# Causal mask of the attention scores moved from TensorE matmuls to a VectorE add ahead of the row maximum

A Trainium2 kernel in raw Bass, reviewed for correctness before it was run.

## The reference

~~~python
import jax, jax.numpy as jnp
from jax import lax
import numpy as np
D_MODEL = 1024
BATCH = 1
SEQ = 512
DEPTH = 2
EPS = 1e-6
NEG_INF = -1e30
FORCE = 1e4
HEAD_DIM = 64
D_MIX = D_MODEL
GDN_HEADS = D_MIX // 4 // HEAD_DIM
GDN_WIDTH = GDN_HEADS * HEAD_DIM
GDN_CONV = 4
GDN_CHUNK = 64
NSA_HEADS = D_MIX // 2 // HEAD_DIM
NSA_WIDTH = NSA_HEADS * HEAD_DIM
NSA_KV_HEADS = 2
NSA_GROUP = NSA_HEADS // NSA_KV_HEADS
NSA_KV_WIDTH = NSA_KV_HEADS * HEAD_DIM
CMP_STRIDE = 16
CMP_LEN = 2 * CMP_STRIDE
SLC_BLOCK = 64
N_SELECT = 16
WINDOW = 512
Q_BLOCK = 128
CONV_WIDTH = D_MIX - GDN_WIDTH - NSA_WIDTH
CONV_GROUPS = 4
CONV_K = 3
ROPE_THETA = 500000.0
ROT_DIM = HEAD_DIM // 4
D_FF = ((8 * D_MODEL + 3 * 256 - 1) // (3 * 256)) * 256
IN_SIZES = (GDN_WIDTH, GDN_WIDTH, GDN_WIDTH, GDN_WIDTH, GDN_HEADS, GDN_HEADS,
            NSA_WIDTH, NSA_KV_WIDTH, NSA_KV_WIDTH, NSA_KV_WIDTH, NSA_KV_WIDTH, NSA_KV_WIDTH, NSA_KV_WIDTH,
            3 * NSA_HEADS, CONV_WIDTH, CONV_WIDTH, CONV_WIDTH)
D_IN = sum(IN_SIZES)
kernel_name = "hymba_style_gdn_nsa_shortconv_trunk"
def rms_norm(x, gain):
    xf = x.astype(jnp.float32)
    y = xf * lax.rsqrt(jnp.mean(xf * xf, axis=-1, keepdims=True) + EPS)
    return (y * gain.astype(jnp.float32)).astype(x.dtype)
def l2_norm(x):
    return x * lax.rsqrt(jnp.sum(x * x, axis=-1, keepdims=True) + EPS)
def causal_depthwise_conv(x, w):
    k = w.shape[0]
    return lax.conv_general_dilated(x, w[:, None, :].astype(x.dtype), window_strides=(1,),
                                    padding=[(k - 1, 0)], dimension_numbers=("NWC", "WIO", "NWC"),
                                    feature_group_count=x.shape[-1])
def rope_tables(positions):
    inv = jnp.float32(ROPE_THETA) ** (-jnp.arange(0, ROT_DIM, 2, dtype=jnp.float32) / ROT_DIM)
    ang = positions.astype(jnp.float32)[..., None] * inv
    return jnp.cos(ang), jnp.sin(ang)
def apply_partial_rope(x, cos, sin):
    extra = x.ndim - 3
    shp = cos.shape[:2] + (1,) * extra + cos.shape[-1:]
    c, s = cos.reshape(shp), sin.reshape(shp)
    half = ROT_DIM // 2
    x1 = x[..., :half].astype(jnp.float32)
    x2 = x[..., half:ROT_DIM].astype(jnp.float32)
    rot = jnp.concatenate([x1 * c - x2 * s, x2 * c + x1 * s], axis=-1).astype(x.dtype)
    return jnp.concatenate([rot, x[..., ROT_DIM:]], axis=-1)
def masked_softmax(scores, mask):
    s = jnp.where(mask, scores.astype(jnp.float32), NEG_INF)
    return jnp.where(mask, jax.nn.softmax(s, axis=-1), 0.0)
def gated_delta_rule(q, k, v, g, beta):
    b, T, h, dk = q.shape
    dv = v.shape[-1]
    n = T // GDN_CHUNK
    q = l2_norm(q.astype(jnp.float32)) * (dk ** -0.5)
    k = l2_norm(k.astype(jnp.float32))
    v = v.astype(jnp.float32)
    def chunks(t):
        return t.reshape(b, n, GDN_CHUNK, h, t.shape[-1]).transpose(0, 3, 1, 2, 4)
    qc, kc, vc = chunks(q), chunks(k), chunks(v)
    gc = g.astype(jnp.float32).reshape(b, n, GDN_CHUNK, h).transpose(0, 3, 1, 2)
    bc = beta.astype(jnp.float32).reshape(b, n, GDN_CHUNK, h).transpose(0, 3, 1, 2)
    gcum = jnp.cumsum(gc, axis=-1)
    tril = jnp.tril(jnp.ones((GDN_CHUNK, GDN_CHUNK), dtype=bool))
    strict = jnp.tril(jnp.ones((GDN_CHUNK, GDN_CHUNK), dtype=bool), -1)
    diff = gcum[..., :, None] - gcum[..., None, :]
    decay = jnp.where(tril, jnp.exp(jnp.where(tril, diff, 0.0)), 0.0)
    kb = kc * bc[..., None]
    a = jnp.where(strict, jnp.einsum("bhncd,bhnsd->bhncs", kb, kc) * decay, 0.0)
    ia = a + jnp.eye(GDN_CHUNK, dtype=jnp.float32)
    rhs = jnp.concatenate([vc * bc[..., None], kb * jnp.exp(gcum)[..., None]], axis=-1)
    sol = lax.linalg.triangular_solve(ia, rhs, left_side=True, lower=True, unit_diagonal=True)
    u, w = sol[..., :dv], sol[..., dv:]
    qk = jnp.where(tril, jnp.einsum("bhncd,bhnsd->bhncs", qc, kc) * decay, 0.0)
    q_dec = qc * jnp.exp(gcum)[..., None]
    k_dec = kc * jnp.exp(gcum[..., -1:] - gcum)[..., None]
    g_last = jnp.exp(gcum[..., -1])
    def step(state, xs):
        u_i, w_i, qd_i, kd_i, qk_i, gl_i = xs
        v_new = u_i - w_i @ state
        o_i = qd_i @ state + qk_i @ v_new
        state = state * gl_i[..., None, None] + jnp.einsum("bhck,bhcv->bhkv", kd_i, v_new)
        return state, o_i
    xs = tuple(jnp.moveaxis(t, 2, 0) for t in (u, w, q_dec, k_dec, qk, g_last))
    s0 = jnp.zeros((b, h, dk, dv), jnp.float32)
    _, o = lax.scan(step, s0, xs)
    return o.transpose(1, 0, 3, 2, 4).reshape(b, T, h, dv)
def compress_blocks(t, pe, w1, w2):
    b, T, g, d = t.shape
    nb = T // CMP_STRIDE
    blk = t.reshape(b, nb, CMP_STRIDE, g, d)
    win = jnp.concatenate([blk[:, :-1], blk[:, 1:]], axis=2) + pe[:, None, :].astype(t.dtype)
    flat = win.transpose(0, 1, 3, 2, 4).reshape(b, nb - 1, g, CMP_LEN * d)
    return jax.nn.gelu(flat @ w1) @ w2
def nsa_attention(q, k_cmp, v_cmp, k_slc, v_slc, k_win, v_win, gate_logits, cos, sin,
                  q_gain, k_gain, cmp_pe, cmp_w1, cmp_w2):
    b, T = q.shape[:2]
    G, R, dh = NSA_KV_HEADS, NSA_GROUP, HEAD_DIM
    kv = lambda t: t.reshape(b, T, G, dh)
    qn = rms_norm(q.reshape(b, T, G, R, dh), q_gain)
    qr = apply_partial_rope(qn, cos, sin)
    kc = rms_norm(compress_blocks(kv(k_cmp), cmp_pe[0], cmp_w1[0], cmp_w2[0]), k_gain[0])
    vc = compress_blocks(kv(v_cmp), cmp_pe[1], cmp_w1[1], cmp_w2[1])
    ks = apply_partial_rope(rms_norm(kv(k_slc), k_gain[1]), cos, sin)
    kw = apply_partial_rope(rms_norm(kv(k_win), k_gain[2]), cos, sin)
    nslc = T // SLC_BLOCK
    n_sel = min(N_SELECT, nslc)
    ks_blk = ks.reshape(b, nslc, SLC_BLOCK, G, dh).transpose(0, 3, 1, 2, 4)
    vs_blk = kv(v_slc).reshape(b, nslc, SLC_BLOCK, G, dh).transpose(0, 3, 1, 2, 4)
    pad = ((0, 0), (WINDOW, 0), (0, 0), (0, 0))
    kw_pad, vw_pad = jnp.pad(kw, pad), jnp.pad(kv(v_win), pad)
    gates = jax.nn.sigmoid(gate_logits.astype(jnp.float32)).reshape(b, T, G, R, 3)
    nc = kc.shape[1]
    cmp_end = jnp.arange(nc) * CMP_STRIDE + CMP_LEN - 1
    ratio = SLC_BLOCK // CMP_STRIDE
    frac = jnp.minimum(CMP_LEN, SLC_BLOCK - CMP_STRIDE * jnp.arange(ratio)).astype(jnp.float32) / CMP_LEN
    scale = dh ** -0.5
    b_ix = jnp.arange(b)[:, None, None, None]
    g_ix = jnp.arange(G)[None, :, None, None]
    def block(i):
        s = i * Q_BLOCK
        tq = s + jnp.arange(Q_BLOCK)
        q_n = lax.dynamic_slice_in_dim(qn, s, Q_BLOCK, 1)
        q_r = lax.dynamic_slice_in_dim(qr, s, Q_BLOCK, 1)
        gt = lax.dynamic_slice_in_dim(gates, s, Q_BLOCK, 1)
        cmask = cmp_end[None, :] <= tq[:, None]
        p_c = masked_softmax(jnp.einsum("bqgrd,bcgd->bgrqc", q_n, kc) * scale, cmask)
        o_c = jnp.einsum("bgrqc,bcgd->bqgrd", p_c.astype(vc.dtype), vc)
        imp = jnp.pad(p_c.sum(axis=2), ((0, 0), (0, 0), (0, 0), (0, 1))).reshape(b, G, Q_BLOCK, nslc, ratio)
        own, spill = imp @ frac, imp @ (1.0 - frac)
        slc = own + jnp.pad(spill[..., :-1], ((0, 0), (0, 0), (0, 0), (1, 0)))
        cur = (tq // SLC_BLOCK)[:, None]
        j = jnp.arange(nslc)[None, :]
        forced = (j == 0) | (j == cur) | (j == cur - 1)
        score = jnp.where(forced, FORCE, jnp.where(j <= cur, slc, -FORCE))
        _, idx = lax.top_k(score, n_sel)
        k_g = ks_blk[b_ix, g_ix, idx].reshape(b, G, Q_BLOCK, n_sel * SLC_BLOCK, dh)
        v_g = vs_blk[b_ix, g_ix, idx].reshape(b, G, Q_BLOCK, n_sel * SLC_BLOCK, dh)
        kpos = (idx[..., None] * SLC_BLOCK + jnp.arange(SLC_BLOCK)).reshape(b, G, Q_BLOCK, -1)
        smask = (kpos <= tq[:, None])[:, :, None]
        p_s = masked_softmax(jnp.einsum("bqgrd,bgqkd->bgrqk", q_r, k_g) * scale, smask)
        o_s = jnp.einsum("bgrqk,bgqkd->bqgrd", p_s.astype(v_g.dtype), v_g)
        kb = lax.dynamic_slice_in_dim(kw_pad, s, Q_BLOCK + WINDOW, 1)
        vb = lax.dynamic_slice_in_dim(vw_pad, s, Q_BLOCK + WINDOW, 1)
        kpos_w = s - WINDOW + jnp.arange(Q_BLOCK + WINDOW)
        dist = tq[:, None] - kpos_w[None, :]
        wmask = (dist >= 0) & (dist < WINDOW) & (kpos_w >= 0)[None, :]
        p_w = masked_softmax(jnp.einsum("bqgrd,bkgd->bgrqk", q_r, kb) * scale, wmask)
        o_w = jnp.einsum("bgrqk,bkgd->bqgrd", p_w.astype(vb.dtype), vb)
        return (gt[..., 0:1] * o_c + gt[..., 1:2] * o_s + gt[..., 2:3] * o_w).astype(q.dtype)
    out = lax.map(block, jnp.arange(T // Q_BLOCK))
    return out.transpose(1, 0, 2, 3, 4, 5).reshape(b, T, NSA_WIDTH)
def setup_inputs(seed: int = 0) -> dict:
    key = jax.random.key(seed)
    ks = jax.random.split(key, 20)
    f32 = jnp.float32
    nrm = lambda k, shp, sc: jax.random.normal(k, shp, f32) * sc
    gain = lambda k, shp: 1.0 + 0.02 * jax.random.normal(k, shp, f32)
    dt = jnp.exp(jax.random.uniform(ks[5], (DEPTH, GDN_HEADS), f32) * (jnp.log(0.1) - jnp.log(0.001)) + jnp.log(0.001))
    return {
        "x": nrm(ks[0], (BATCH, SEQ, D_MODEL), 1.0),
        "positions": jnp.tile(jnp.arange(SEQ, dtype=jnp.int32)[None, :], (BATCH, 1)),
        "attn_norm": gain(ks[1], (DEPTH, D_MODEL)),
        "w_in": nrm(ks[2], (DEPTH, D_MODEL, D_IN), D_MODEL ** -0.5),
        "gdn_conv_w": nrm(ks[3], (DEPTH, GDN_CONV, 3 * GDN_WIDTH), GDN_CONV ** -0.5),
        "gdn_a_log": jnp.log(jax.random.uniform(ks[4], (DEPTH, GDN_HEADS), f32, 1.0, 16.0)),
        "gdn_dt_bias": dt + jnp.log(-jnp.expm1(-dt)),
        "gdn_norm": gain(ks[6], (DEPTH, HEAD_DIM)),
        "nsa_q_norm": gain(ks[7], (DEPTH, HEAD_DIM)),
        "nsa_k_norm": gain(ks[8], (DEPTH, 3, HEAD_DIM)),
        "nsa_cmp_pe": nrm(ks[9], (DEPTH, 2, CMP_LEN, HEAD_DIM), 0.1),
        "nsa_cmp_w1": nrm(ks[10], (DEPTH, 2, CMP_LEN * HEAD_DIM, HEAD_DIM), (CMP_LEN * HEAD_DIM) ** -0.5),
        "nsa_cmp_w2": nrm(ks[11], (DEPTH, 2, HEAD_DIM, HEAD_DIM), HEAD_DIM ** -0.5),
        "conv_w": nrm(ks[12], (DEPTH, CONV_K, CONV_WIDTH), CONV_K ** -0.5),
        "w_out": nrm(ks[13], (DEPTH, D_MIX, D_MODEL), D_MIX ** -0.5),
        "ffn_norm": gain(ks[14], (DEPTH, D_MODEL)),
        "w_gate_up": nrm(ks[15], (DEPTH, D_MODEL, 2 * D_FF), D_MODEL ** -0.5),
        "w_down": nrm(ks[16], (DEPTH, D_FF, D_MODEL), D_FF ** -0.5),
    }
def reference(x, positions, attn_norm, w_in, gdn_conv_w, gdn_a_log, gdn_dt_bias, gdn_norm,
              nsa_q_norm, nsa_k_norm, nsa_cmp_pe, nsa_cmp_w1, nsa_cmp_w2, conv_w, w_out,
              ffn_norm, w_gate_up, w_down):
    b, T, _ = x.shape
    cos, sin = rope_tables(positions)
    split_at = [int(v) for v in np.cumsum(IN_SIZES)[:-1]]
    for l in range(DEPTH):
        h = rms_norm(x, attn_norm[l])
        proj = h @ w_in[l]
        (gq, gk, gv, gz, gb, ga, nq, kcmp, vcmp, kslc, vslc, kwin, vwin, ngate,
         cb, cc, cx) = jnp.split(proj, split_at, axis=-1)
        qkv = jax.nn.silu(causal_depthwise_conv(jnp.concatenate([gq, gk, gv], axis=-1), gdn_conv_w[l]))
        hq, hk, hv = jnp.split(qkv, 3, axis=-1)
        heads = lambda t: t.reshape(b, T, GDN_HEADS, HEAD_DIM)
        g = -jnp.exp(gdn_a_log[l].astype(jnp.float32)) * jax.nn.softplus(
            ga.astype(jnp.float32) + gdn_dt_bias[l].astype(jnp.float32))
        beta = jax.nn.sigmoid(gb.astype(jnp.float32))
        o_gdn = gated_delta_rule(heads(hq), heads(hk), heads(hv), g, beta)
        o_gdn = (rms_norm(o_gdn, gdn_norm[l]) * jax.nn.silu(heads(gz).astype(jnp.float32)))
        o_gdn = o_gdn.reshape(b, T, GDN_WIDTH).astype(x.dtype)
        o_nsa = nsa_attention(nq, kcmp, vcmp, kslc, vslc, kwin, vwin, ngate, cos, sin,
                              nsa_q_norm[l], nsa_k_norm[l], nsa_cmp_pe[l], nsa_cmp_w1[l], nsa_cmp_w2[l])
        o_conv = cb * causal_depthwise_conv(cc * cx, conv_w[l])
        mix = jnp.concatenate([o_gdn, o_nsa.astype(x.dtype), o_conv.astype(x.dtype)], axis=-1)
        x = x + mix @ w_out[l]
        h2 = rms_norm(x, ffn_norm[l])
        gate, up = jnp.split(h2 @ w_gate_up[l], 2, axis=-1)
        x = x + (jax.nn.silu(gate) * up) @ w_down[l]
    return x
_drawn_inputs = setup_inputs
def setup_inputs(seed=0):
    import zlib
    import numpy as np
    out = dict(_drawn_inputs(seed))
    spreads = {}
    factors = {'gdn_norm': 6.793, 'nsa_q_norm': 8.0, 'nsa_k_norm': 8.0, 'ffn_norm': 2.808}
    for name, (base, spread) in spreads.items():
        noise = np.random.default_rng([zlib.crc32(name.encode()), seed]).standard_normal(out[name].shape)
        drawn = base * np.exp(spread * noise) if base else spread * noise
        out[name] = __import__('jax').numpy.asarray(drawn.astype(out[name].dtype))
    for name, factor in factors.items():
        out[name] = (out[name] * factor).astype(out[name].dtype)
    return out
~~~

## The kernel before

This version passed the check below.

Parts that the change does not touch are left out, as marked.

~~~python
from collections import namedtuple
from contextlib import ExitStack
import numpy as np
import concourse.bass as bass
from concourse import mybir
F32 = mybir.dt.float32
F32R = mybir.dt.float32r
BF16 = mybir.dt.bfloat16
I32 = mybir.dt.int32
ALU = mybir.AluOpType
ACT = mybir.ActivationFunctionType
AX = mybir.AxisListType.X
P = 128
EPS = 1e-6
NEG = -1e30
HEAD = 64
CMP_STRIDE, CMP_LEN = 16, 32
ROPE_THETA = 500000.0
ROT = HEAD // 4
HALF = ROT // 2
SLOT = 288
N_PARAMS = 16
N_PLAIN = 3
N_TSLOTS = 5
T_ORDER = ("T1", "T2", "T4", "T3")
T_READY = (2, 3, 3, 4)
LAG_TRANSPOSE, LAG_PV = 3, 6
N_SLOTS = 24
CMP_SLOTS = (8, 9)
RECUR_SLOTS = (3, 6, 10, 12)
EVACUATE_FIRST = (3, 5, 14)
OG_SLOT = 13
OUT_SLOTS = (22, 23)
RSQRT_SEED = 1597463007.0
Params = namedtuple("Params", "an fn cw scw alog dtb gng qg kg pe_c w2c")
class Semaphores(dict):
    def __init__(self, nc, ctx):
        self.nc, self.ctx = nc, ctx
    def __missing__(self, name):
        self[name] = self.ctx.enter_context(self.nc.semaphore(name))
# ... lines 41 to 43 left out
PER_LAYER = {
# ... lines 45 to 66 left out
def trunk(nc, A, out):
    T, D = A["x"].shape[1:]
    DEPTH = A["w_in"].shape[0]
    DFF = A["w_down"].shape[1]
    NT, KD = T // P, D // P
    GH, NH, NG = D // 4 // HEAD, D // 2 // HEAD, 2
    GW, NW, KW = GH * HEAD, NH * HEAD, NG * HEAD
    NC = T // CMP_STRIDE - 1
    NW1 = NC + 2
    FT = DFF // P // 2
    assert (T, D, GH, NH) == (512, 1024, 4, 8) and FT * 2 * P == DFF
    o = np.cumsum([0, GW, GW, GW, GW, GH, GH, NW] + [KW] * 6 + [3 * NH, GW, GW, GW]).tolist()
    GQ, GK, GV, GZ, GB, GA, NQ, KC, VC, KS, VS, KWN, VWN, NGT, CB, CC, CX = o[:17]
    ZG = GA + GH - GZ
    CHUNKS = [("gq", GQ, 256, "C"), ("gk", GK, 256, "C"), ("gv", GV, 256, "C"), ("zg", GZ, ZG + 3 * NH, "T"),
# ... lines 82 to 85 left out
    N_IN = len(CHUNKS)
    N_OUT = 2 * (D // 512)
    OUT_KS = ((2, 3, 6, 7), (0, 1, 4, 5))
    OUT_BANKS = ((2, 3, 0, 1), (4, 5, 6, 7))
    DOWN = [(0, 4), (4, 4), (8, FT - 8)]
    PER_HALF = FT + 2 * len(DOWN)
    FFN0 = N_IN + N_OUT
    N_CHUNKS = FFN0 + 2 * PER_HALF
# ... lines 94 to 106 left out
    PAIR = (((0, 0, 0), (0, 0, 1), (0, 0, 2)), ((1, 0, 0), (1, 0, 1), (1, 0, 2)),
# ... lines 108 to 110 left out
    PAIR_MM = (0, 0, 0, 0, 2, 1, 1, 1)
    PAIR_TILES = ((), (), (), (), (0, 1), (), (2,), (3,))
    GROUPS = [(c, g, "dve" if CHUNKS[c][0] in ("gq", "gk", "gv", "cx", "cb") else "act")
              for c in range(N_IN) if CHUNKS[c][3] != "B"
              for g in range({"C": 2, "T": NT, "A": len(PAIR)}[CHUNKS[c][3]])]
    IN_BANKS = 3
# ... lines 117 to 126 left out
    BANK_USERS = [e for n, (_, g, e) in enumerate(GROUPS) for _ in (PAIR_TILES[g] if paired(n) else (0,))]
    BANKS = [b % IN_BANKS for b in range(len(BANK_USERS) - 2)] + [1, 0]
# ... lines 129 to 135 left out
    with ExitStack() as ctx:
        def sb(name, shape, dt=F32):
            return ctx.enter_context(nc.sbuf_tensor(name, shape, dt))
        ctx.enter_context(nc.allow_non_contiguous_dma(reason="small transposed parameter loads"))
        S = Semaphores(nc, ctx)
# ... lines 141 to 165 left out
        spare = under.enter_context(nc.sbuf_tensor("spare", [P, KD * T], F32))
# ... lines 167 to 170 left out
        idle_w = under.enter_context(nc.sbuf_tensor("idle_w", [P, 4, KD * SLOT], F32))
# ... lines 172 to 175 left out
        ahi = ffn.enter_context(nc.sbuf_tensor("aT_hi", [P, FT, T], F32R))
        alo = ffn.enter_context(nc.sbuf_tensor("aT_lo", [P, FT, T], F32R))
        ft = ffn.enter_context(nc.sbuf_tensor("ffn_tmp", [P, 2, T], F32))
        shi = ffn.enter_context(nc.sbuf_tensor("sT_hi", [P, KD, T], F32R))
        slo = ffn.enter_context(nc.sbuf_tensor("sT_lo", [P, KD, T], F32R))
        t_ring = ffn.enter_context(nc.sbuf_tensor("t_ring", [P, N_TSLOTS - 1, 2, T], F32R))
# ... lines 182 to 184 left out
        t_last = under.enter_context(nc.sbuf_tensor("t_last", [P, 2, T], F32R))
        under.close()
        pbuf = sb("pbuf", [P, 2432])
        ps = ctx.enter_context(nc.psum_tensor("ps", [P, 8, 512], F32))
# ... lines 189 to 207 left out
        L = at(6144, NT * GH, P)
        XW = T + CMP_LEN
# ... lines 210 to 214 left out
        TD, TDT = at(11264, NT * GH, P), at(13312, NT * GH, P)
# ... lines 216 to 243 left out
        MIX_LO = [0, 5, 1, 2, 3, 4, 6, 7]
        d_in = nc.dram_tensor("diag_in", [4, 16, 32, 32], F32).ap()
        d_out = nc.dram_tensor("diag_out", [2, 4, 16, 32, 32], F32).ap()
# ... lines 247 to 272 left out
        def rsqrt(chain, y, v, t):
            V = nc.vector
# ... lines 275 to 289 left out
        def input_hi(act, ks, l):
            for k in ks:
                act.wait_ge(*S.at("hps", k + 1, l))
                nc.scalar.activation(hhi[:, k, :], ps[:, 4 + k % 4, :], ACT.Copy, scale=prm[l].an[:, k:k + 1]
                                     ).then_inc(S["hhi"], 1)
        def input_lo(dve, ks, l):
            for k in ks:
                dve.wait_ge(*S.at("hhi", k + 1, l))
                nc.vector.scalar_tensor_tensor(out=hlo[:, k, :], in0=ps[:, 4 + k % 4, :], scalar=prm[l].an[:, k:k + 1],
                                               in1=hhi[:, k, :].bitcast(F32), op0=ALU.mult, op1=ALU.subtract
                                               ).then_inc(S["hlo"], 1)
        def input_block(t, k):
            return nc.tensor.transpose(ps[:, 4 + k % 4, t * P:(t + 1) * P], x[:, t, k * P:(k + 1) * P], ident[:])
# ... lines 303 to 404 left out
        A_QUARTERS = {"A11": (0, 0), "A12": (4, 0), "A22": (4, 1)}
        S_QUARTERS = {"S2": (0, 0), "S3": (0, 1), "S4": (4, 0), "S1": (4, 1)}
        S_PARTS = ((0, 0), (4, 1), (0, 1), (4, 0))
# ... lines 408 to 422 left out
        def slot_of(k):
            v, s = divmod(k, 3)
            return v // 2, v % 2, s
        def tiles_of(s):
            return ((0, 1), (2,), (3,))[s]
        def bank_of(k):
# ... lines 429 to 444 left out
        HOP_STEP = 3 * 26 + 2
        HOPS = 5
# ... lines 447 to 458 left out
        DIAG_BANK, HALF_BANK = 6, 5
        QN_BANKS = (1, 2, 3, 7)
        K_BANKS = (4, 5)
        Q_BANKS = (6, 1, 4, 5)
        CSC_BANKS = (6, 7)
# ... lines 464 to 481 left out
        def sync_layer(sp, l):
# ... lines 483 to 536 left out
            if l + 1 < DEPTH:
                for c in range(2):
                    sp.wait_ge(*S.at("w_lo", splits(N_CHUNKS - 2 + c), l))
                    _, c0, w, _ = CHUNKS[c]
                    sp.dma_start(slot(raw, c, KD, w),
                                 A["w_in"][l + 1].rearrange("(k p) n -> p k n", p=P)[:, :, c0:c0 + w]).then_inc(S[f"prefetched{c}"], 16)
        def sync_finish(sp):
            for half in range(2):
# ... lines 545 to 549 left out
        def tensor_layer(pe, l):
# ... lines 551 to 565 left out
            def first_transpose(k):
                pe.wait_ge(*S.at("hlo", k - 3, l))
                for t in range(NT):
                    mm = input_block(t, k)
                mm.then_inc(S["hps"], 1)
            def tile_transposes(t, m):
                pe.wait_ge(*S.at("x_down", 12 + t + 1, m - 1))
                if t == 0:
                    pe.wait_ge(*S.at("hlo", 4, m))
                for k in range(4, KD):
                    mm = input_block(t, k)
# ... lines 577 to 591 left out
            def raw_tile(t):
                pe.wait_ge(*S.at("x_res", NT + t + 1, l))
                if t == 0:
                    pe.wait_ge(*S.at("hlo", KD + KD // 2, l))
                    pe.wait_ge(*S.at("full", KD // 2, l))
                for k in range(KD // 2, KD):
# ... lines 598 to 600 left out
            def first_groups():
# ... lines 602 to 627 left out
                for g in range(2):
                    three_pass(ps[:, in_bank(g), :], lambda b, k: W[b][:, k, g * P:(g + 1) * P], lambda b, k: h[b][:, k, :],
                               2, range(KD), False, True, S["mm"])
                    if g == 0:
                        root_rows()
            def three_pass(out_ap, a, b, part, kts, first, last, sem=None):
                ab, bb = ((0, 0), (0, 1), (1, 0))[part]
                for i, k in enumerate(kts):
# ... lines 636 to 639 left out
            def in_group(n, part):
# ... lines 641 to 653 left out
                W = (slot(whi, c, KD, w), slot(wlo, c, KD, w))
# ... lines 655 to 729 left out
            def gdn_cumsum():
                pe.wait_ge(*S.at("g", 1, l))
                nc.tensor.matmul(ps[:, 7, 0:16], tri[:], gsc[:, 0, :], start=True, stop=True)
                nc.tensor.matmul(ps[:, 7, 16:32], ones[:], gsc[:, 0, :], start=False, stop=True,
                                 skip_group_check=True).then_inc(S["gsum"], 1)
            def gdn_grams(t):
                if t == 0:
# ... lines 737 to 747 left out
                for par in range(2):
                    rows = slice(par * HEAD, (par + 1) * HEAD)
                    for j in range(2):
                        nc.tensor.matmul(ps[:, 3 + par, j * P:(j + 1) * P], kT[rows, j, cols], kT[rows, j, cols],
                                         start=(j == 0), stop=True, skip_group_check=True)
                for par in range(2):
                    rows = slice(par * HEAD, (par + 1) * HEAD)
                    for j in range(2):
                        mm = nc.tensor.matmul(ps[:, 5 + par, j * P:(j + 1) * P], kT[rows, j, cols], qT[rows, j, cols],
                                              start=(j == 0), stop=True, skip_group_check=True)
                mm.then_inc(S["gram"], 1)
            def batch(bank, lhs, rhs):
# ... lines 760 to 853 left out
                for t in range(NT):
                    mm = nc.tensor.transpose(ps[:, Q_BANKS[m], t * P:(t + 1) * P], nq2[:, t, m * P:(m + 1) * P], ident[:])
                mm.then_inc(S["qps"], 1)
            def cmp_scores(half):
                pe.wait_ge(*S.at("qnT", 2 + 2 * half, l))
                pe.wait_ge(*S.at("qlo", 1, l))
                for m in (2 * half, 2 * half + 1):
                    for t in range(NT):
                        c0 = (m % 2 * 4 + t) * 64
                        mm = nc.tensor.matmul(ps[:, CSC_BANKS[m // 2], c0:c0 + 63], qnT[:, m, t * P:(t + 1) * P],
                                              kcT[:].rearrange("p r c -> p (r c)")[:, 0:63],
                                              start=(m % 2 == 0 and t == 0), stop=True, skip_group_check=True)
                    if m % 2:
                        mm.then_inc(S["csc"], 1)
            def cmp_transpose(par):
                pe.wait_ge(*S.at("cprob", par + 1, l))
                if par:
                    pe.wait_ge(*S.at("PcT", 1, l))
                else:
                    pe.wait_ge(*S.at("state", 2, l))
                for t in range(NT):
                    mm = nc.tensor.transpose(ps[:, 7, t * P:(t + 1) * P],
                                             Pc[:, par, 4 * t:4 * t + 4, :].rearrange("p j c -> p (j c)"), ident[:])
                mm.then_inc(S["cpt"], 1)
            def scores(k):
                p, br, s = slot_of(k)
                b0 = bank_of(k)
                if k == 0:
                    pe.wait_ge(*S.at("klo", 1, l))
                    pe.wait_ge(*S.at("qlo", 1, l))
                    pe.wait_ge(*S.at("qnT", 3, l))
                elif k == 1:
                    pe.wait_ge(*S.at("ev_dve", 10, l))
                    pe.wait_ge(*S.at("qlo", 2, l))
                elif k == 3:
                    pe.wait_ge(*S.at("klo", 2, l))
                elif k == 6:
                    pe.wait_ge(*S.at("qlo", 4, l))
                if k >= 2:
                    pe.wait_ge(*S.at("exp", exps_before(k - 1), l))
                for i in tiles_of(s):
                    n, c0 = max(256, (i + 1) * P), 256 if i == 1 else 0
                    for part in range(3):
                        for a in range(2):
                            rows = slice(a * HEAD, (a + 1) * HEAD)
                            nc.tensor.matmul(ps[:, b0 + a, c0:c0 + n],
                                             hhi[rows, (p, 4 + p, p)[part], i * P:(i + 1) * P],
                                             hlo[rows, (br, br, 2 + br)[part], 0:n],
                                             start=part == 0 and i != 1, stop=False, skip_group_check=True)
                if k % 6 == 5 and k >= 11:
                    cmp_pv((k - 11) // 6)
                for i in tiles_of(s):
                    c0 = 256 if i == 1 else 0
                    for a in range(2):
                        if i == 0:
                            mm = nc.tensor.matmul(ps[:, b0 + a, 0:256], identb[:], negm[:], start=False, stop=True,
                                                  skip_group_check=True)
                        else:
                            mm = nc.tensor.matmul(ps[:, b0 + a, c0 + i * P:c0 + (i + 1) * P], identb[:], negm[:, 0:P],
                                                  start=False, stop=True, skip_group_check=True)
                mm.then_inc(S["score"], 1)
            def p_transpose(k):
                s = k % 3
                for a in range(2):
                    pe.wait_ge(*S.at("pscaled", 2 * k + a + 1, l))
                    if k:
                        pe.wait_ge(*S.at("pTa" if a else "pTd", k, l))
                    else:
                        pe.wait_ge(*S.at("qlo", 4, l))
                    for b, (i, j) in enumerate(blocks_of(s)):
                        mm = nc.tensor.transpose(ps[:, 4 + a, b * P:(b + 1) * P], prob_of(k, a, i)[:, j * P:(j + 1) * P], ident[:])
                    mm.then_inc(S["ptr"], 1)
            def pv(v):
                p, br = divmod(v, 2)
                if v == 0:
                    pe.wait_ge(*S.at("cadd", 4, l))
                elif br == 0:
                    pe.wait_ge(*S.at("mix_lo", p, l))
                for s in range(3):
                    k = 3 * v + s
                    pe.wait_ge(*S.at("pTd", k + 1, l))
                    pe.wait_ge(*S.at("pTa", k + 1, l))
                    pieces = ((0, 0, 2, 0), (1, 1, 1, 2)) if s == 0 else tuple((s + 1, j, 1, j) for j in range(s + 2))
                    for i, j, n, b in pieces:
                        for g in range(NG):
                            rows, v0 = slice(g * HEAD, (g + 1) * HEAD), br * 256 + P + g * HEAD
                            mm = nc.tensor.matmul(ps[rows, 6, i * P:(i + n) * P], kv[:, j, v0:v0 + HEAD],
                                                  pT_of(k, g)[:, b * P:(b + n) * P],
                                                  start=br == 0 and i == 0 and j == 0, stop=False, skip_group_check=True)
                mm.then_inc(S["pv"], 1)
            def cmp_pv(p):
                rows = slice(p // 2 * HEAD, (p // 2 + 1) * HEAD)
                if p == 0:
                    pe.wait_ge(*S.at("PcT", 2, l))
                nc.tensor.matmul(ps[:, 6, :], vcr[rows, :], PcT[rows, p % 2, :],
                                 start=False, stop=True, skip_group_check=True).then_inc(S["cpv"], 1)
            def recur_first(t):
                if t:
                    pe.wait_ge(*S.at("state", t, l))
                else:
                    pe.wait_ge(*S.at("cadd", 2, l))
                if t == 2:
                    pe.wait_ge(*S.at("PcT", 2, l))
                for j in range(2):
                    mm = nc.tensor.matmul(ps[:, 7, j * P:(j + 1) * P], wT[:, j, t * P:(t + 1) * P], state[:, j, :],
                                          start=(j == 0), stop=True, skip_group_check=True)
                mm.then_inc(S["wS"], 1)
            def recur_second(t):
                pe.wait_ge(*S.at("vnew", t + 1, l))
                pe.wait_ge(*S.at("qkmask", 1, l))
                for j in range(2):
                    nc.tensor.matmul(ps[:, 7, j * P:(j + 1) * P], kdec[:, t, j * P:(j + 1) * P], vnew[:, j * P:(j + 1) * P],
                                     start=(j == 0), stop=True, skip_group_check=True)
                for j in range(2):
                    nc.tensor.matmul(ps[:, 7, 256 + j * P:256 + (j + 1) * P], qdT[:, j, t * P:(t + 1) * P], state[:, j, :],
                                     start=False, stop=False, skip_group_check=True)
                for h in range(GH):
                    c0 = 256 + h * HEAD
                    mm = nc.tensor.matmul(ps[:, 7, c0:c0 + HEAD], qkT[:, t * GH + h, :], vnew[:, h * HEAD:(h + 1) * HEAD],
                                          start=False, stop=True, skip_group_check=True)
                mm.then_inc(S["oS"], 1)
            def gdn_out(m):
# ... lines 976 to 982 left out
            def out_part(pair, half, t, js, first, last):
                c = N_IN + 2 * pair + half
                W = (slot(whi, c, KD // 2, 512), slot(wlo, c, KD // 2, 512))
                for part in range(3):
                    ab, bb = ((0, 0), (0, 1), (1, 0))[part]
                    for j in js:
                        mm = nc.tensor.matmul(ps[:, OUT_BANKS[pair][t], :], mix[ab](OUT_KS[half][j])[:, t * P:(t + 1) * P],
                                              W[bb][:, j, :], start=first and part == 0 and j == js[0],
                                              stop=last and part == 2 and j == js[-1], skip_group_check=True)
                return mm
            def out_filler(t):
# ... lines 994 to 998 left out
                if t == 2:
                    pe.wait_ge(*S.at("exp", exps_before(24), l))
                mm = out_part(0, 0, t, range(4), True, False)
                if t == NT - 1:
                    mm.then_inc(S["mm"], 1)
# ... lines 1004 to 1037 left out
            for t in range(NT):
                out_part(0, 1, t, range(3), False, False)
                if t == 0:
                    pe.wait_ge(*S.at("mix_lo", 4, l))
                out_part(0, 1, t, range(3, 4), False, True).then_inc(S["mm"], 1)
            pe.wait_ge(*S.at("w_lo", N_IN + 3, l))
            for t in range(NT):
                mm = out_part(1, 0, t, range(4), True, False)
                if t == 0:
                    raw_first_half()
            mm.then_inc(S["mm"], 1)
            pe.wait_ge(*S.at("w_lo", N_IN + 4, l))
            for t in range(NT):
                out_part(1, 1, t, range(4), False, True).then_inc(S["mm"], 1)
                if t:
                    raw_tile(t - 1)
            def ffn_first():
                pe.wait_ge(*S.at("w_lo", splits(FFN0), l))
                W = (slot(whi, FFN0, KD, 256), slot(wlo, FFN0, KD, 256))
                h = (hhi, hlo)
                pe.wait_ge(*S.at("hlo", KD + KD // 2, l))
                for s in range(2):
                    for part in range(3):
                        three_pass(ps[:, ffn_bank(0, s), :], lambda b, k: W[b][:, k, s * P:(s + 1) * P], lambda b, k: h[b][:, k, :],
                                   part, range(KD // 2), part == 0, False)
                        if s == 0 and part == 1:
                            raw_tile(NT - 1)
                pe.wait_ge(*S.at("hlo", KD + KD, l))
                for s in range(2):
                    for part in range(3):
# ... lines 1068 to 1072 left out
                mm.then_inc(S["rootps"], 1)
            def block_product(c, a, b, out, first, last):
                for part in range(3):
                    wb, ab = ((0, 0), (0, 1), (1, 0))[part]
# ... lines 1077 to 1081 left out
            def fast_block(cnt):
                c, j = chunk_of(cnt), cnt - N_PLAIN
                X, Y, Z = (fast_bank(cnt, name) for name in "XYZ")
# ... lines 1085 to 1090 left out
                pe.wait_ge(*S.at("w_lo", splits(c) - 1, l))
                block_product(c, "A11", "B11", X, True, False).then_inc(S["prod"], 1)
                if cnt == N_PLAIN:
                    pe.wait_ge(*S.at("sum_lo", 4, l))
# ... lines 1095 to 1099 left out
                pe.wait_ge(*S.at("sum_lo", 4 + 4 * j + 1, l))
                block_product(c, "S1", "T1", Z, True, False).then_inc(S["prod"], 1)
                pe.wait_ge(*S.at("p_copy", 3 * j + 1, l))
                pe.wait_ge(*S.at("sum_lo", 4 + 4 * j + 2, l))
                block_product(c, "S2", "T2", Y, False, False).then_inc(S["prod"], 1)
                pe.wait_ge(*S.at("w_lo", splits(c), l))
                block_product(c, "A12", "B21", X, False, True).then_inc(S["prod"], 1)
                pe.wait_ge(*S.at("p_copy", 3 * j + 3, l))
                pe.wait_ge(*S.at("sum_lo", 4 + 4 * j + 4, l))
                block_product(c, "S3", "T3", Y, False, False).then_inc(S["prod"], 1)
                pe.wait_ge(*S.at("p_add", 2 * j + 1, l))
                block_product(c, "S4", "B22", Z, False, True).then_inc(S["mm"], 1)
                pe.wait_ge(*S.at("p_add", 2 * j + 2, l))
                block_product(c, "A22", "T4", Y, False, True).then_inc(S["mm"], 1)
            for f in range(2):
                for i in range(FT):
# ... lines 1116 to 1125 left out
                    W = (slot(whi, c, KD, 256), slot(wlo, c, KD, 256))
# ... lines 1127 to 1136 left out
                for ch in range(2):
                    for q, (k0, kn) in enumerate(DOWN):
# ... lines 1139 to 1142 left out
                        W = (slot(whi, c, kn, 512), slot(wlo, c, kn, 512))
# ... lines 1144 to 1163 left out
        def scalar_layer(act, l):
# ... lines 1165 to 1214 left out
            def raw_hi(c):
                act.wait_ge(*S.at("ffn_gains", 16, l))
                for k in (2 * c, 2 * c + 1):
                    act.wait_ge(*S.at("hps", KD + k + 1, l))
                    nc.scalar.activation(hhi[:, k, :], ps[:, k % 4, :], ACT.Copy, scale=prm[l].fn[:, k:k + 1]
                                         ).then_inc(S["hhi"], 1)
            def raw_full(c):
                for k in range(4 * c, 4 * c + 4):
                    act.wait_ge(*S.at("hlo", KD + k + 1, l))
                    nc.scalar.activation(sums[:, k, :], ps[:, k % 4, :], ACT.Copy, scale=prm[l].fn[:, k:k + 1]
                                         ).then_inc(S["full"], 1)
# ... lines 1226 to 1418 left out
            for br in range(2):
                act.wait_ge(*S.at("kps", br + 1, l))
                ev(hlo[:, br, :], ps[:, K_BANKS[br], :]).then_inc(S["khi"], 1)
            def unroped_T(m):
                act.wait_ge(*S.at("qnps", m + 1, l))
                ev(qnT[:, m, :], ps[:, QN_BANKS[m], :]).then_inc(S["qnT"], 1)
            def query_hi(m):
                act.wait_ge(*S.at("qps", m + 1, l))
                ev(hhi[:, m, :], ps[:, Q_BANKS[m], :]).then_inc(S["qhi"], 1)
            def exp(k, a):
                s = k % 3
                if a == 0:
                    act.wait_ge(*S.at("nmax", k + 1, l))
                    if k >= 6:
                        act.wait_ge(*S.at("ptr", 2 * (k - 5), l))
                for i in tiles_of(s):
                    col = att_at(k) + (2 * a + i if s == 0 else a)
                    c0 = 256 if i == 1 else 0
                    nc.scalar.activation(prob_of(k, a, i), ps[:, bank_of(k) + a, c0:c0 + (i + 1) * P], ACT.Exp,
                                         bias=att[:, 0, col:col + 1], accum_out=att[:, 1, col:col + 1]).then_inc(S["exp"], 1)
            def evacuate(k):
                act.wait_ge(*S.at("ptr", 2 * k + 2, l))
# ... lines 1441 to 1557 left out
        def pool_layer(pool, chain, l):
# ... lines 1559 to 1674 left out
            for k in range(N_SLOTS):
# ... lines 1676 to 1681 left out
                if k in (6, 7):
                    v = Pc[:, k - 6].rearrange("p (t j) c -> p t j c", j=4)
                    nc.gpsimd.tensor_tensor(v, v, cok[:].rearrange("p t (o c) -> p t o c", o=1)
                                            .broadcast_to([P, NT, 4, 32]), ALU.mult).then_inc(S["cprob"], 1)
                if k == OG_SLOT + 5:
                    pool.wait_ge(*S.at("oroot", 1, l))
# ... lines 1688 to 1708 left out
        def vector_layer(dve, chain, l):
            V = nc.vector
            def unscale(bank):
                return V.tensor_tensor(ps[:, bank, :], ps[:, bank, :], rbt[:], ALU.mult)
            def raw_lo(c):
                for k in (2 * c, 2 * c + 1):
                    dve.wait_ge(*S.at("hhi", KD + k + 1, l))
                    V.scalar_tensor_tensor(out=hlo[:, k, :], in0=ps[:, k % 4, :], scalar=prm[l].fn[:, k:k + 1],
                                           in1=hhi[:, k, :].bitcast(F32), op0=ALU.mult, op1=ALU.subtract
                                           ).then_inc(S["hlo"], 1)
            def token_roots():
                dve.wait_ge(*S.at("ssq1", 8, l))
# ... lines 1721 to 1794 left out
            def gates():
# ... lines 1796 to 1800 left out
                chain(V.tensor_tensor(th4(y), gbuf[:, :, GH:2 * GH], row4(prm[l].dtb), ALU.add))
                V.scalar_tensor_tensor(out=a, in0=y, scalar=-1.0, in1=y, op0=ALU.mult, op1=ALU.max).then_inc(S["gy"], 1)
                dve.wait_ge(*S.at("gexp", 1, l))
                chain(V.tensor_scalar(gsc[:, 1, :], gsc[:, 1, :], 0.5, 0.5, ALU.mult, ALU.add))
# ... lines 1805 to 1852 left out
            def diag_merge():
# ... lines 1854 to 1865 left out
                chain(V.tensor_tensor(prod, row(Dm[:, 16:32, 0:16]), big(th), ALU.mult))
                V.tensor_reduce(v3.rearrange("p c k -> p k c"), prod, AX, ALU.add).then_inc(S["vprod"], 1)
                dve.wait_ge(*S.at("vprod", 1, l))
                dve.wait_ge(*S.at("img_act", 2, l))
# ... lines 1870 to 1893 left out
            def k_norm(br):
                k, r3 = k4(br), st[:, 5, br * 8:(br + 1) * 8].rearrange("p (t g o) -> p t g o", t=NT, o=1)
                chain(V.tensor_tensor(k, k, r3.broadcast_to([P, NT, NG, HEAD]), ALU.mult))
                V.tensor_tensor(k, k, prm[l].kg[:, 1 + br:2 + br, :].rearrange("p (o a) d -> p o a d", o=1)
                                .broadcast_to([P, NT, NG, HEAD]), ALU.mult).then_inc(S["kgain"], 1)
            def rope(v, w, n):
                if l == 0:
                    dve.wait_ge(S["rope"], 1)
                cs, sn = (cossin[:, i].rearrange("p t (o f) -> p t o f", o=1).broadcast_to([P, NT, n, HALF]) for i in range(2))
                buf = ktmp if n == NG else rot
                x1c, x2s, x1s = (buf[:, i, 0:NT * n * HALF].rearrange("p (t h f) -> p t h f", t=NT, f=HALF) for i in range(3))
# ... lines 1905 to 1916 left out
            def q_norm(t):
# ... lines 1918 to 1920 left out
                r3 = st[:, 4, t * 8:(t + 1) * 8].rearrange("p (h o) -> p h o", o=1)
                chain(V.tensor_tensor(q3, q3, r3.broadcast_to([P, NH, HEAD]), ALU.mult))
                V.tensor_tensor(q3, q3, prm[l].qg[:].rearrange("p (o d) -> p o d", o=1).broadcast_to([P, NH, HEAD]), ALU.mult
                                ).then_inc(S["qn"], 1)
            def hop_dve(s):
# ... lines 1926 to 1945 left out
            for n in range(len(GROUPS)):
# ... lines 1947 to 1964 left out
                if n == 23:
                    dve.wait_ge(*S.at("ngth", 1, l))
                    chain(V.tensor_scalar(ngt[:], ngt[:], 0.5, 0.5, ALU.mult, ALU.add))
                    for br in range(2):
                        dve.wait_ge(*S.at("ksq", br + 1, l))
                        V.tensor_reduce(st[:, 1, br * 8:(br + 1) * 8], jq[:, br, :].rearrange("p (a d) -> p a d", d=HEAD),
                                        AX, ALU.add).then_inc(S["kred"], 1)
                    dve.wait_ge(*S.at("kred", 2, l))
                    chain(V.tensor_scalar(st[:, 3, 0:16], st[:, 1, 0:16], 1.0 / HEAD, EPS, ALU.mult, ALU.add))
# ... lines 1974 to 1981 left out
                if 27 <= n <= 30:
                    t = n - 27
                    dve.wait_ge(*S.at("qsq", t + 1, l))
                    V.tensor_reduce(st[:, 0, t * 8:(t + 1) * 8], jq[:, t % 2, :].rearrange("p (a d) -> p a d", d=HEAD),
                                    AX, ALU.add).then_inc(S["qred"], 1)
                if n == 30:
                    q_statistics()
# ... lines 1989 to 2007 left out
                    g = n - 30
                    dve.wait_ge(*S.at("ev_dve", g + 7, l))
                    short_conv(g)
                if n == 30:
                    q_norm(0)
                if n == 32:
                    q_norm(2)
                    q_norm(3)
            dve.wait_ge(*S.at("qn", 4, l))
            rope(*(v.rearrange("p t (h d) -> p t h d", h=NH) for v in (nq, nq2)), NH)
            dve.nop().then_inc(S["roped"], 1)
            conv_gate(len(GROUPS) - 1)
            def key_lo(br):
                dve.wait_ge(*S.at("khi", br + 1, l))
                lo_part(hlo[:, 2 + br, :], ps[:, K_BANKS[br], :], hlo[:, br, :], S["klo"])
            def query_lo(m):
                dve.wait_ge(*S.at("qhi", m + 1, l))
                lo_part(hhi[:, 4 + m, :], ps[:, Q_BANKS[m], :], hhi[:, m, :], S["qlo"])
            def cmp_softmax(step):
                cst, cfac = st[:, 0, :], st[:, 1, :]
                if step == 0:
                    dve.wait_ge(*S.at("cmem", 1, l))
                    for b in (1, 0):
                        dve.wait_ge(*S.at("csc", b + 1, l))
                        for par in range(2):
                            V.tensor_tensor(Pc[:, par].rearrange("p (t j g) c -> p j g t c", t=NT, j=2)[:, b, :, :, 0:NC],
                                            ps[:, CSC_BANKS[b], :].rearrange("p (r t g c) -> p r g t c", r=2, t=NT, g=2)[:, par, :, :, 0:NC],
                                            cneg[:, :, 0:NC].rearrange("p (o t) c -> p o t c", o=1).broadcast_to([P, 2, NT, NC]),
                                            ALU.add).then_inc(S["cadd"], 1)
                elif step == 1:
                    dve.wait_ge(*S.at("cadd", 4, l))
                    V.tensor_reduce(cst, Pc.rearrange("p a b c -> p (a b) c")[:, :, 0:NC], AX, ALU.max).then_inc(S["cmx"], 1)
                else:
                    dve.wait_ge(*S.at("cexp", 1, l))
                    chain(V.tensor_reduce(cst, Pc.rearrange("p a b c -> p (a b) c")[:, :, 0:NC], AX, ALU.add))
                    chain(V.reciprocal(cst, cst))
                    for par in range(2):
                        ins = V.tensor_tensor(cfac.rearrange("p (r t j g) -> p r t j g", r=2, t=NT, j=2)[:, par],
                                              cst.rearrange("p (r t j g) -> p r t j g", r=2, t=NT, j=2)[:, par],
                                              ngt[:].rearrange("p t (g j r b) -> p r b t j g", g=2, j=2, r=2)[:, par, 0], ALU.mult)
                    ins.then_inc(S["cfac"], 1)
            def maximum(k):
                s, b0, col = k % 3, bank_of(k), att_at(k)
                dve.wait_ge(*S.at("score", k + 1, l))
                if s == 0:
                    v, n = ps[:, b0:b0 + 2, :].rearrange("p a (i c) -> p (a i) c", i=2), 4
                else:
                    v, n = ps[:, b0:b0 + 2, 0:(s + 2) * P], 2
                V.tensor_reduce(att[:, 0, col:col + n], v, AX, ALU.max, negate=True).then_inc(S["nmax"], 1)
            def invert_sum(k):
                dve.wait_ge(*S.at("exp", exps_before(k + 1), l))
                a = att[:, 1, att_at(k):att_at(k) + (4 if k % 3 == 0 else 2)]
                V.reciprocal(a, a).then_inc(S["inverse"], 1)
            def evacuate(k):
                dve.wait_ge(*S.at("ptr", 2 * k + 1, l))
                if k >= 6:
                    dve.wait_ge(*S.at("pv", k // 3 - 1, l))
                V.tensor_copy(pT_of(k, 0), ps[:, 4, 0:width(k % 3)]).then_inc(S["pTd"], 1)
            def mix_lo(p):
                dve.wait_ge(*S.at("mix_hi", p + 1, l))
                lo_part(alo[:, MIX_LO[2 + p], :], ps[:, 6, :], ahi[:, 2 + p, :], S["mix_lo"])
            def recurrence(t, part):
                if part == 0:
                    dve.wait_ge(*S.at("wS", t + 1, l))
                    V.tensor_tensor(vnew, vb[:, t, :], ps[:, 7, 0:GW], ALU.subtract).then_inc(S["vnew"], 1)
                    return
                dve.wait_ge(*S.at("oS", t + 1, l))
                V.tensor_copy(og[:, t, :], ps[:, 7, 256:512])
                for j in range(2):
                    for par in range(2):
                        r = slice(par * HEAD, (par + 1) * HEAD)
                        ins = V.scalar_tensor_tensor(out=state[r, j, r], in0=state[r, j, r], scalar=glc[r, t, j:j + 1],
                                                     in1=ps[r, 7, j * P + par * HEAD:j * P + (par + 1) * HEAD],
                                                     op0=ALU.mult, op1=ALU.add)
                ins.then_inc(S["state"], 1)
            def gdn_finish(part):
                if part == 0:
                    dve.wait_ge(*S.at("osq", 1, l))
                    V.tensor_reduce(st[:, 0, 0:16], zt.rearrange("p t (h d) -> p (t h) d", d=HEAD), AX, ALU.add
                                    ).then_inc(S["ored"], 1)
                    return
                v, y, w = st[:, 1, 0:16], st[:, 2, 0:16], st[:, 3, 0:16]
                if part == 1:
                    dve.wait_ge(*S.at("ored", 1, l))
                    chain(V.tensor_scalar(v, st[:, 0, 0:16], 1.0 / HEAD, EPS, ALU.mult, ALU.add))
                    chain(V.tensor_scalar(y.bitcast(I32), v.bitcast(I32), -0.5, RSQRT_SEED, ALU.mult, ALU.add))
                chain(V.tensor_tensor(w, y, y, ALU.mult))
                chain(V.scalar_tensor_tensor(out=w, in0=w, scalar=-0.5, in1=v, op0=ALU.mult, op1=ALU.mult))
                ins = V.scalar_tensor_tensor(out=y, in0=w, scalar=1.5, in1=y, op0=ALU.add, op1=ALU.mult)
                if part < 3:
                    chain(ins)
                else:
                    ins.then_inc(S["oroot"], 1)
            def lo_part(dst, full, hi, done):
# ... lines 2102 to 2179 left out
            def z_add(cnt):
                dve.wait_ge(*S.at("p_copy", 3 * (cnt - N_PLAIN) + 3, l))
                Z = fast_bank(cnt, "Z")
# ... lines 2183 to 2284 left out
_INS = ["x", "positions", "attn_norm", "w_in", "gdn_conv_w", "gdn_a_log", "gdn_dt_bias", "gdn_norm", "nsa_q_norm",
        "nsa_k_norm", "nsa_cmp_pe", "nsa_cmp_w1", "nsa_cmp_w2", "conv_w", "w_out", "ffn_norm", "w_gate_up", "w_down"]
def kernel(**inputs):
# ... lines 2288 to 2293 left out
    for name in _INS:
        a = _np.ascontiguousarray(inputs[name])
        arrays[f"in_{name}"] = a
        aps[name] = nc.dram_tensor(f"in_{name}", a.shape, _mybir.dt.from_np(a.dtype), kind="ExternalInput").ap()
    out = nc.dram_tensor("out", inputs["x"].shape, F32, kind="ExternalOutput").ap()
# ... lines 2299 to 2302 left out
~~~

## The change

Each score slot used to end with identity-times-`negm` matmuls that added the causal mask inside PSUM, which cost TensorE time in every slot. The mask matmuls are removed, and the last pass of the score product now closes the group and raises `score`. VectorE adds the triangular part of `negm` in place to the diagonal blocks, then takes the negated row maxima. In the slot that holds query tiles 0 and 1, tile 0's maximum now covers only its own 128 keys, so the unused block beside it needs no mask.

~~~diff
--- before.py
+++ after.py
@@ -895,24 +895,15 @@
                     n, c0 = max(256, (i + 1) * P), 256 if i == 1 else 0
                     for part in range(3):
                         for a in range(2):
                             rows = slice(a * HEAD, (a + 1) * HEAD)
-                            nc.tensor.matmul(ps[:, b0 + a, c0:c0 + n],
-                                             hhi[rows, (p, 4 + p, p)[part], i * P:(i + 1) * P],
-                                             hlo[rows, (br, br, 2 + br)[part], 0:n],
-                                             start=part == 0 and i != 1, stop=False, skip_group_check=True)
+                            mm = nc.tensor.matmul(ps[:, b0 + a, c0:c0 + n],
+                                                  hhi[rows, (p, 4 + p, p)[part], i * P:(i + 1) * P],
+                                                  hlo[rows, (br, br, 2 + br)[part], 0:n],
+                                                  start=part == 0 and i != 1, stop=part == 2, skip_group_check=True)
+                mm.then_inc(S["score"], 1)
                 if k % 6 == 5 and k >= 11:
                     cmp_pv((k - 11) // 6)
-                for i in tiles_of(s):
-                    c0 = 256 if i == 1 else 0
-                    for a in range(2):
-                        if i == 0:
-                            mm = nc.tensor.matmul(ps[:, b0 + a, 0:256], identb[:], negm[:], start=False, stop=True,
-                                                  skip_group_check=True)
-                        else:
-                            mm = nc.tensor.matmul(ps[:, b0 + a, c0 + i * P:c0 + (i + 1) * P], identb[:], negm[:, 0:P],
-                                                  start=False, stop=True, skip_group_check=True)
-                mm.then_inc(S["score"], 1)
             def p_transpose(k):
                 s = k % 3
                 for a in range(2):
                     pe.wait_ge(*S.at("pscaled", 2 * k + a + 1, l))
@@ -2049,12 +2040,19 @@
             def maximum(k):
                 s, b0, col = k % 3, bank_of(k), att_at(k)
                 dve.wait_ge(*S.at("score", k + 1, l))
                 if s == 0:
-                    v, n = ps[:, b0:b0 + 2, :].rearrange("p a (i c) -> p (a i) c", i=2), 4
+                    diag = ps[:, b0:b0 + 2, :].rearrange("p a (q c) -> p a q c", c=P)[:, :, 0:4:3, :]
+                    chain(V.tensor_tensor(diag, diag, negm[:, 0:P].rearrange("p (a q c) -> p a q c", a=1, q=1)
+                                          .broadcast_to([P, 2, 2, P]), ALU.add))
+                    first = att[:, 0, col:col + 4].rearrange("p (a i) -> p a i", i=2)
+                    V.tensor_reduce(first[:, :, 0], ps[:, b0:b0 + 2, 0:P], AX, ALU.max, negate=True)
+                    V.tensor_reduce(first[:, :, 1], ps[:, b0:b0 + 2, 2 * P:4 * P], AX, ALU.max, negate=True).then_inc(S["nmax"], 1)
                 else:
-                    v, n = ps[:, b0:b0 + 2, 0:(s + 2) * P], 2
-                V.tensor_reduce(att[:, 0, col:col + n], v, AX, ALU.max, negate=True).then_inc(S["nmax"], 1)
+                    diag = ps[:, b0:b0 + 2, (s + 1) * P:(s + 2) * P]
+                    chain(V.tensor_tensor(diag, diag, negm[:, 0:P].rearrange("p (a c) -> p a c", a=1).broadcast_to([P, 2, P]), ALU.add))
+                    V.tensor_reduce(att[:, 0, col:col + 2], ps[:, b0:b0 + 2, 0:(s + 2) * P], AX, ALU.max, negate=True
+                                    ).then_inc(S["nmax"], 1)
             def invert_sum(k):
                 dve.wait_ge(*S.at("exp", exps_before(k + 1), l))
                 a = att[:, 1, att_at(k):att_at(k) + (4 if k % 3 == 0 else 2)]
                 V.reciprocal(a, a).then_inc(S["inverse"], 1)
~~~

## The check

The check is the build for the chip, then a run in the instruction-level simulator with its race detector on. The run must end, and the outputs must be finite and agree with the reference within bounds. The ways it can end:

A. it passes
B. a data race: two accesses to the same memory (SBUF, PSUM or DRAM) that nothing orders, a PSUM bank conflict among them
C. a semaphore race: a wait that different increments can meet, or an increment or clear that is not ordered with a wait and can change what the wait sees
D. deadlock or hang: instructions wait on each other for ever, whether the build finds the cycle, the simulator stops, or the run times out
E. NaN or inf turns up in an output or on the way
F. wrong values: finite, but they differ from the reference by more than the check allows
G. a read of memory that was never written or still holds another tile's data, or an access out of bounds
H. the build refuses the kernel: no space, an operand or instruction that the hardware rules do not allow, or a check of the builder such as low-precision accumulation
I. the chip stops the program with an error

## The review, before the run

**Which columns are masked.** In slot type 0, tile 0 has `c0 = 0, n = 256` and tile 1 has `c0 = 256, n = 256`.
- The diagonal blocks are columns 0:128 and 384:512, which are blocks 0 and 3 of four. `[:, :, 0:4:3, :]` picks exactly those.
- Block 1 (128:256) holds future keys for tile 0 and is no longer masked. The first reduce reads `0:P` and the exponential reads `c0:c0 + (i + 1) * P`, which is 0:128. Nothing reads block 1.
- Slot types 1 and 2 mask 256:384 and 384:512, where the old matmuls put the mask for i = 2 and i = 3.
- The orientation is unchanged: identity times `negm` gave `negm[q, c]`, and the elementwise add uses the same rows and columns.

**Maxima layout.** The exponential's bias column is `2 * a + i`. `first` is `(a i)` with i = 2, so `first[:, :, 0]` writes columns 0 and 2 and `first[:, :, 1]` writes 1 and 3. They match.

**PSUM accumulation.** `start` is unchanged. Tile 0's first pass clears the bank's bits, and tile 1's first pass overwrites columns 256:512, whose bits are clear. Tile 0 now has `stop=True` before tile 1 accumulates in the same bank. The Trainium skill's PSUM page says `last_mm` behaves like 0x0. `recur_second` already closes columns 0:256 and then accumulates in 256:512 of bank 7 in the same way.

**TensorE to VectorE.** `score` rises once per slot, on the last product matmul (last tile, part 2, a = 1). Earlier matmuls finish in order. The count per layer is still 24.

**VectorE to itself.** The add is wrapped in `chain(...)`, the kernel's idiom for dependent operations such as `chain(V.reciprocal(cst, cst))`. The reduces therefore read finished data. The two reduces of slot type 0 write disjoint columns. The increment on the second covers the first, as `cmp_softmax` and `recurrence` already assume.

**VectorE to ScalarE to TensorE.** `exp` waits on `nmax`, which follows both the add and the reduces. TensorE reuses a bank pair only after `exps_before(k - 1)`, so it is ordered after the new write as well. There is still one `nmax` increment per slot, and no new wait closes a cycle.

**Ordering of `negm`.** VectorE may hold no direct wait on its setup. TensorE read `negm` in slot 0 with no wait between the product matmuls and the mask matmuls. Its knowledge at the new `score` increment is therefore the same, and it passes to VectorE through that wait.

**`score` before `cmp_pv`.** `cmp_pv` has its own `cpv` increment and writes bank 6. Its wait on `PcT` 2 no longer precedes `score` 12. `recur_first(2)` also waits on `PcT` 2, and `RECUR_SLOTS` puts that step at slot 10, so VectorE should lose no ordering. The order of bank 6 matmuls is unchanged.

**Operands.** The add has one PSUM input and one SBUF input. The in-place PSUM add has a precedent in `unscale`, and the output is fp32. The access pattern has three free dimensions, as in the `cadd` operation. Reading two banks in one instruction was already done by the old reduce.

**Numerics.** A masked score becomes score plus a huge negative number in fp32, as before. Each row keeps its diagonal key, so the maximum is a real score and masked exponentials are 0. With T = 512 and all eight blocks selected, both branches need only the causal mask.

**Least trusted place.** The stepped slice `0:4:3` must yield two blocks (rounding up), or the shape would disagree with `[P, 2, 2, P]`. The add also reads `negm` directly, apparently a narrower dtype than fp32. A shape disagreement would be a build refusal. NumPy-style slicing gives indices 0 and 3, and VectorE converts its inputs to fp32. The placement of `negm` is hidden, but both layers use it and later phases wait on results derived from these slots.

Chances: A 87%, B 4%, C 1%, D 1%, E 1%, F 2%, G 1%, H 3%, I 0%.

Forecast: A

## The result

The version passed the check. It also gave the right result on a Trainium2 chip.

## Which parts matter

Each of these was run through the same check:

- the change without its part at lines 899 to 914 (from `nc.tensor.matmul(ps[:, b0 + a, c0:c0 + n],`) of the kernel before: passed the check
- the change without its part at lines 2053 to 2056 (from `v, n = ps[:, b0:b0 + 2, :].rearrange("p a (i c) -> p (a i) c", i=2), 4`) of the kernel before: produced NaN or inf ("NonfiniteError: att has 1 nonfinite elements, 0.78125%")

## Why

**The maximum must cover exactly what the exponential reads.** This is the place the failing run points to.
- In `exp`, the columns are `c0:c0 + (i + 1) * P` with `c0 = 256 if i == 1 else 0`: tile 0 reads 0:128, tile 1 reads 256:512, tile 2 reads 0:384 and tile 3 reads 0:512.
- The new reduces cover `0:P`, `2 * P:4 * P` and `0:(s + 2) * P`, which are the same four ranges.
- The largest exponent is therefore 0, each row's sum is at least about 1, and `V.reciprocal(a, a)` stays finite.

The old slot-type-0 reduce covered 256 columns for tile 0. That was safe because the 256-wide mask matmul also covered the unused block 128:256.

With the mask matmuls removed and the old reduce kept, the check reported `att has 1 nonfinite elements, 0.78125%`. That is one of 128 elements, as many as one column of `att` holds.

The printed code leaves one natural path. Only tile 0 then has a maximum wider than its exponential. If a future key in block 1 beats all of 0:128 by about 100, every exponential underflows, the sum is 0 and its reciprocal is infinite.

Scores that spread are plausible, because `nsa_q_norm` and `nsa_k_norm` are both multiplied by 8. The other three ranges agree even in the old reduce, so they cannot give a zero sum. The report does not print the row, the column or the instruction, so this path is inferred. The reciprocal writes two or four columns at once, so one in 128 fits a later read of a single column better than the reciprocal's own write.

That run also lacked the VectorE add. Keeping the add but reducing over 256 columns was not run; by the same arithmetic it would be at least as exposed, since masking leaves early rows fewer keys.

**The mask itself.** The add reaches blocks 0 and 3 in slot type 0, and the last 128 columns otherwise, the triangular blocks the matmuls masked. The run that kept the TensorE mask beside the VectorE add also passed. Masking twice does no harm, since a masked score is only pushed further down. The full version shows that the VectorE add alone is enough.

**Order on VectorE.** The add is inside `chain(...)` and the reduces follow it. `nmax` rises on the last reduce, once per slot. A reduce placed before the add would take maxima over future keys (not run).

**Order across engines.** `mm.then_inc(S["score"], 1)` now sits on the last product matmul, and `maximum` waits on `score` at `k + 1`. `exp` waits on `nmax`. From slot 2 on, the score matmuls wait for `exps_before(k - 1)`, and the exponentials counted there lie behind the new VectorE writes of their slots. The race detector accepted this.

**Accumulation.** `start=part == 0 and i != 1` is unchanged. Tile 0 now closes with `stop=part == 2` before tile 1 adds to the same bank in other columns. The Trainium skill's PSUM page says the closing flag acts like no flag, and the bits over tile 1's columns are still clear, so its first pass overwrites. Giving tile 1 `start=True` would clear tile 0's bits, but not its finished data (not run).

**Not settled.** The bodies of `chain`, `bank_of` and `exps_before` and the setup of `negm` are not printed. The runs show that they suffice here, not by how much.

## On a chip

A simulator pass alone leaves open whether back-to-back VectorE instructions see each other's results on silicon; the Trainium skill's VectorE page measures stale same-engine reads when no semaphore separates them, and here `chain(...)` stands between the add and the reduces. This version also gave the right result on a Trainium2 chip, which answers the question for that run only.

## The review in hindsight

The forecast was right. The deciding step was the column count under "Which columns are masked", ending in "Nothing reads block 1." It matched the new first reduce, `0:P`, against the exponential's 0:128. The run with the old reduce put back, which also lacked the add, fits the view that this match carries weight: it produced a nonfinite element in `att`.

One flaw is real but small. The review treated block 1 only as data nobody reads, and its numerics paragraph covered masked scores, the diagonal key and the causal mask, but not unmasked scores outside the exponential's range. It did not say that a maximum wider than the exponential's range can drive a row's sum to zero and its reciprocal to infinity. The old `v, n` line beside `(i + 1) * P` in `exp` shows that.

The place it trusted least, the stepped slice and the dtype of `negm`, built and ran. Its arguments about `negm` and about `score` moving ahead of `cmp_pv` rested partly on lines left out, and it said so for the placement of `negm`.

## What to carry to other kernels

When a mask moves or shrinks, list every reader of the region that is no longer masked, and include the row maximum as well as the exponential. The maximum should span exactly the columns the exponential sums; if it spans more, an unmasked stray value can underflow the whole row, and the reciprocal of its sum is infinite. When a mask add moves to the engine that reduces, check that the add is ordered before the reduce by more than program order, and that the signal to the next engine comes after both.
